# A change to a kernel

A Trainium2 kernel in raw Bass. Each change is traced through the code before it is run; then its result is given, and at the end why.

## The inputs

From the reference program:

~~~python
D_MODEL = 1024
BATCH = 1
SEQ = 512
DEPTH = 2
GRID_W = 64
CTX_LEN = 256
QBLK = 128
ROPE_THETA = 10000.0
EPS = 1e-6
POOL_GROUPS = 4
POOL_CH = 64
POOL_DIM = POOL_GROUPS * POOL_CH
POOL_WINDOWS = (2, 4, 8, 16)
HEAD_DIM = 64
GQA_HEADS = 12
GQA_KV_HEADS = 4
GQA_GROUP = GQA_HEADS // GQA_KV_HEADS
GQA_Q_DIM = GQA_HEADS * HEAD_DIM
GQA_KV_DIM = GQA_KV_HEADS * HEAD_DIM
L0_IN = POOL_DIM + GQA_Q_DIM + 2 * GQA_KV_DIM
L0_MIX = POOL_DIM + GQA_Q_DIM
MLA_HEADS = 8
MLA_NOPE = 64
MLA_ROPE = 32
MLA_QK = MLA_NOPE + MLA_ROPE
MLA_V = 64
MLA_Q_LORA = 384
MLA_KV_LORA = 256
NA_HEADS = 8
NA_HEAD_DIM = 64
NA_DIM = NA_HEADS * NA_HEAD_DIM
NA_ROWS = 8
NA_COLS = 16
L1_IN = MLA_Q_LORA + MLA_KV_LORA + MLA_ROPE + 3 * NA_DIM
L1_MIX = MLA_HEADS * MLA_V + NA_DIM
FFN_DIM = -(-8 * D_MODEL // (3 * 256)) * 256
DEPTH_2 = 1
N_HEADS = D_MODEL // HEAD_DIM
N_MOBA = N_HEADS // 4
N_FOX = (N_HEADS - N_MOBA) // 2
N_DIL = N_HEADS - N_MOBA - N_FOX
N_ALIBI = N_MOBA + N_DIL
def setup_inputs(seed=0):
    out = dict(first_inputs(seed))
    for name, value in second_inputs(seed + 1).items():
        if name != "x":
            out[name + "_2"] = value
    return out
def setup_inputs(seed=0):
    import zlib
    import numpy as np
    out = dict(_drawn_inputs(seed))
    spreads = {}
    factors = {'l0_norm_mix': 3.039,
     'l0_pool_scale': 3.076,
     'l0_q_gain': 8.0,
     'l0_k_gain': 8.0,
     'l1_norm_mix': 6.691,
     'l1_mla_q_a_gain': 8.0,
     'l1_mla_kv_a_gain': 4.081,
     'l1_mla_q_gain': 8.0,
     'l1_mla_k_gain': 8.0,
     'l1_na_q_gain': 8.0,
     'l1_na_k_gain': 8.0,
     'l1_na_rpb': 8.0,
     'attn_norm_2': 2.983,
     'q_gain_2': 6.324,
     'k_gain_2': 6.273,
     'out_gain_2': 37.494,
     'mlp_norm_2': 10.606}
    for name, (base, spread) in spreads.items():
        noise = np.random.default_rng([zlib.crc32(name.encode()), seed]).standard_normal(out[name].shape)
        drawn = base * np.exp(spread * noise) if base else spread * noise
        out[name] = jnp.asarray(drawn.astype(out[name].dtype))
    for name, factor in factors.items():
        out[name] = (out[name] * factor).astype(out[name].dtype)
    return out
~~~

## The kernel

This version passes the check below. Parts that the changes do not touch are left out, as marked.

~~~python
from contextlib import ExitStack
import numpy as np
import concourse.bass as bass
from concourse import mybir
ALU = mybir.AluOpType
ACT = mybir.ActivationFunctionType
F32 = mybir.dt.float32
F32R = mybir.dt.float32r
AX_X = mybir.AxisListType.X
P = 128
D = 1024
KD = D // P
TX, TC = 512, 256
T = TX + TC
# ... lines 15 to 31 left out
X_CTX = ((0, TX), (TX, TC))
# ... lines 33 to 35 left out
    mats = np.zeros((P, 7, P), np.float32)
# ... lines 37 to 56 left out
    rope = np.stack([np.cos(a0), np.sin(a0)], 1).astype(np.float32)
# ... lines 58 to 90 left out
def build(nc, A, out):
    with ExitStack() as ctx:
# ... lines 93 to 101 left out
        xT = sb("xT", [P, KD, T])
# ... lines 103 to 105 left out
        scr = sb("scr", [P, 8, T])
        sq, qr, tmp, rsb = (scr[:, 2 * i:2 * i + 2] for i in range(4))
        ssq = sb("ssq", [P, T])
        rt = sb("rt", [P, 2, TX])
        vreg = sb("vreg", [P, 2 * T])
        rope = sb("rope", [P, 2, TX])
        mats = sb("mats", [P, 6, P])
        qmask = sb("qmask", [12, 6])
        vrow = sb("vrow", [P, 2, P])
        vcol = sb("vcol", [P, 2, P])
        mod = sb("mod", [P, 2, 48, 2])
        amix = sb("amix", [P, 4, KD, 2])
# ... lines 118 to 120 left out
        poolw = sb("poolw", [P, 2, P])
        eps = sb("eps", [P, 1])
# ... lines 123 to 125 left out
        stat = sb("stat", [P, 4, 80])
        ss12 = sb("ss12", [P, 2, 3, 4])
        G = [ctx.enter_context(nc.psum_tensor(f"G{i}", [P, 1024], F32)) for i in range(4)]
        pad_dram = nc.dram_tensor("rpb_padded", (NAH * 15, 47), F32, kind="Internal").ap()
        hhi = big_a[:, 0:KD * T].rearrange("p (k t) -> p k t", k=KD)
        hlo = big_a[:, KD * T:].rearrange("p (k t) -> p k t", k=KD)
        ahi = big_b[:, 0:KD * T].rearrange("p (k t) -> p k t", k=KD)
        alo = big_b[:, KD * T:].rearrange("p (k t) -> p k t", k=KD)
        af, bf = plain_a[:], plain_b[:]
        def part(base, at, *dims):
            n = int(np.prod(dims))
            v = base[:, at:at + n]
            if len(dims) == 1:
                return v
            return v.rearrange("p (a b) -> p a b", a=dims[0])
        ident, ones_d, blk64, ones_q, ones_kv, rot64 = (mats[:, i, :] for i in range(6))
        halves = vrow[:, 0, :]
        q0T, k0T = part(bf, 0, 6, T), part(bf, 6 * T, 2, T)
        PB = 8 * T
        UPW = 8 + TX + 8 + 8 + TC + 8
        upad, ptmp = part(bf, PB, 2, UPW), part(bf, PB + 2 * UPW, 2, UPW)
# ... lines 147 to 179 left out
        rsm3 = rope[0:8, 1, :].rearrange("p (a b) -> p a b", a=4)
        sqg = [ssq[:, 0:TX], arow[:, 0, :]]
        nrm3 = part(bf, 4096, KD, TX)
        fhi = big_b[:, 0:4096].rearrange("p (k t) -> p k t", k=KD)
        flo = big_b[:, 4096:8192].rearrange("p (k t) -> p k t", k=KD)
# ... lines 185 to 191 stand in the diff
            def __init__(self, tiles):
                self.tiles = tiles
            def __getitem__(self, at):
# ... lines 195 to 221 left out
        gfree = [sem(f"gfree{i}") for i in range(4)]
        plan = {}
# ... lines 224 to 233 left out
        def plan_unit(key, split=True, n_dmas=1, r=None):
# ... lines 235 to 243 left out
        def plan_aux(key, group=None):
            if group is None:
                group = cnt["g"]
                cnt["g"] += 1
            plan[key] = (cnt["a"], group)
            cnt["a"] += 1
            return group
        def plan_ada(l, i):
            for q in range(4):
                plan_unit(("ada", l, i, q), split=False)
                if q:
# ... lines 255 to 267 stand in the diff
        def plan_inputs(st, units, vts, sums, two=(), ada=()):
            seq = []
            open_group = None
# ... lines 271 to 293 left out
        def item(s, dst, gain, n, mat, rope=False, raw_at=None, start=True, stop=True, members=None, parts=None):
# ... lines 295 to 297 left out
        at = 0
        for name, n in (("c", 8), ("c_ctx", 8), ("an2", 8), ("mn2", 8), ("pscale", 2), ("qa", 3), ("kva", 2),
                        ("og2", 8), ("q2", 8), ("k2", 8), ("q0", 1), ("k0", 1), ("nq", 1), ("nk", 1),
                        ("mq", 1), ("mk", 1)):
            VC[name] = at
            at += n
# ... lines 304 to 310 stand in the diff
        for i in range(2):
            S0[i] = item(i, k0T[:, i], vc("k0"), T, blk64, rope=True)
        for t, n in enumerate(L0_Q):
# ... lines 314 to 320 stand in the diff
        plan_aux(("pool", 0))
        plan_aux(("pool", 1))
        def plan_square(key, ada=()):
# ... lines 324 to 356 left out
        LAT_Q, LAT = 4, 10
# ... lines 358 to 489 left out
        FOX_TILES = [2, 3, 4]
        GROUPS3 = [(0, 3, 384), (3, 6, 384), (6, 8, 256)]
        FOX_AT = [0, 128, 384, 768]
# ... lines 493 to 536 left out
            if 3 <= n < PA3.n + 3:
                PA3.take(("pv", n - 3))
        PH = {}
# ... lines 540 to 546 stand in the diff
        stage_sems("in2", "fg", "cum")
        stage_sems("latent", "hi", "lo")
        stage_sems("lat", "wkv", "cos", "gain", "table", "krsq", "step", "square", "ss", "std", "tok", "vcopy")
        stage_sems("att2", "rpb0", "rpb1", "mask", "table")
        stage_sems("fin", "x", "copy", "out")
        BASE = {}
        def shared_sems(names, stages):
            for i, name in enumerate(names):
                s = sem(name)
                total = 0
                for st, counts in stages:
                    PH[st, name.split("_")[-1]] = s
                    BASE[st, name.split("_")[-1]] = total
                    total += counts[i]
# ... lines 561 to 565 left out
        shared_sems(("in_vcopy", "in_vdone", "in_square", "in_std", "in_normed", "in_rotated"),
                    [("in0", input_counts(S0, L0_V)), ("in1", input_counts(S1, range(4))),
                     ("in2", input_counts(S2, range(8)))])
        shared_sems(("pair_scores", "pair_max", "pair_prob", "pair_turned", "pair_pta", "pair_ptd", "pair_pv", "pair_ofree",
                     "pair_rs", "pair_rst", "pair_rsm", "pair_rb", "pair_nrm", "pair_hi", "pair_lo"),
                    [(C.st, (C.n, 2 * C.n, 2 * C.n, len(C.by), C.n_act, C.n_dve, C.n, len(C.use), C.tiles, C.tiles, C.tiles)
# ... lines 572 to 578 stand in the diff
        def when(what, count):
            return PH[what], count + BASE.get(what, 0)
        def product_of(key, j=0):
# ... lines 582 to 585 left out
        def auxiliary(key):
            return aux_done, plan[key][0] + 1
        def group_of(key):
            return plan[key][-1]
        def release(ins, key):
            return ins.then_inc(gfree[group_of(key) % 4], 1)
        def free(eng, key):
            eng.sem_inc(gfree[group_of(key) % 4], 1)
        def ps(key, n=T, rows=P):
            return G[group_of(key) % 4][0:rows, 0:n]
        block = ctx.enter_context(nc.Block())
        @block.sync
        def _(sp):
# ... lines 599 to 605 left out
            with nc.allow_non_contiguous_dma(reason="small vectors"):
# ... lines 607 to 611 left out
                for key, src in (("c", two("c", P)), ("c_ctx", rows_of("c_ctx"))):
                    sp.dma_start(vrow[VC[key]:VC[key] + KD, 1, :], src).then_inc(PH["set", "cond"], 16)
                for q in range(RING):
                    load_ada(0, 0, q)
                sp.dma_start(mats[:, 1:6], A["mats"][:, 1:6]).then_inc(PH["set", "mats"], 16)
# ... lines 617 to 623 left out
                    ins = sp.dma_start(raw[:, r % RING, 0:rows, at:at + width], src)
                    ins.then_inc(landed[r % RING], 16)
                    at += width
# ... lines 627 to 633 stand in the diff
                for n in range(len(cols)):
                    if n == 0 or n > len(ada_groups):
                        load(plan[st, "U", n][1], [(w[:, :, c:c + m], m) for c, m in cols[n]])
                    if n < len(ada_groups):
                        load(plan[st, "U", n + 1][1], [(w[:, :, c:c + m], m) for c, m in cols[n + 1]])
                        ada(*ada_groups[n])
# ... lines 640 to 651 left out
            def paired_rows(m):
                r = plan["wout", 0, m][1]
                cols = slice(P * m, P * m + P)
# ... lines 655 to 728 left out
            pool.tensor_copy(zpad[0:NAH * 15, 8:39], zrow[0:NAH * 15, ::-1]).then_inc(PH["set", "pad"], 1)
# ... lines 730 to 778 left out
            def link(ins):
                step[0] += 1
                ins.then_inc(PH["att3", "slope"], 1)
                pool.wait_ge(PH["att3", "slope"], step[0])
# ... lines 783 to 892 left out
        def _(act):
            n_split = cnt["u"]
            def upper(u, j=0):
                r = unit_ring[u]
                act.wait_ge(landed[r % RING], ring_total[r] + 16 * j)
                if u >= 2:
                    act.wait_ge(unit_done, u - 1 + 4 * j)
                act.activation(whi[:, u % 2], raw[:, r % RING], ACT.Copy).then_inc(hi_done, 1)
            chain = [0]
            def link(ins):
                chain[0] += 1
                ins.then_inc(act_step, 1)
                act.wait_ge(act_step, chain[0])
            def root_table():
                act.activation(spare[:], eps[:], ACT.Sqrt)
            def ada(l, i):
                act.wait_ge(*product_of(("ada", l, i, 3)))
                turn = i + 12 * l
                if turn >= 2:
                    act.wait_ge(*auxiliary(("adaT", (turn - 2) // 12, (turn - 2) % 12)))
                key = ("ada", l, i, 3)
                release(act.activation(arow[:, turn % 2, :], G[group_of(key) % 4][:, 0:512], ACT.Copy), key)
            def residual_square(i, m, n):
                act.wait_ge(*when((f"res{i}", "x"), m + 1))
                if m >= 2:
                    act.wait_ge(*when((f"res{i}", "ssq"), m - 1))
                act.activation(sq[:, m % 2, 0:n], xT[:, m, 0:n], ACT.Square).then_inc(PH[f"res{i}", "sq"], 1)
            def norm(i, ranges, shift):
                n = sum(r[1] for r in ranges)
                act.wait_ge(*auxiliary(("norm", i)))
                release(act.activation(rsb[:, 1, 0:n // P], ps(("norm", i), n // P), ACT.Sqrt, bias=eps[:, 0:1]),
                        ("norm", i))
                act.wait_ge(gfree[group_of(("norm", i)) % 4], group_of(("norm", i)) // 4 + 1)
                act.sem_inc(PH[f"norm{i}", "std"], 1)
                for k in range(KD):
                    act.wait_ge(*when((f"norm{i}", "tmp"), k + 1))
                    for q, (t0, w) in enumerate(ranges):
                        ins = act.activation(hhi[:, k, t0:t0 + w], tmp[:, k % 2, t0:t0 + w], ACT.Identity,
                                             bias=shift(k, q))
                    ins.then_inc(PH[f"norm{i}", "hi"], 1)
            def inputs(st, sums, vts, n_units, other, prefetch=True, ada_groups=()):
                vs = sorted(vts)
                done_std = 0
                for n in range(n_units + 1):
                    if n < n_units:
# ... lines 938 to 954 left out
                        if n in sums:
# ... lines 956 to 962 left out
                            order = it["parts"] or whole
# ... lines 964 to 968 left out
                            for out_at, (src_at,) in order(sq[:, s % 2, 0:w], (ps(key, w),)):
                                ins = act.activation(out_at, src_at, ACT.Square)
                            ins.then_inc(PH[st, "square"], 1)
                            act.wait_ge(*when((st, "square"), s + 1))
                            free(act, key)
                        if n in other:
# ... lines 975 to 981 stand in the diff
                        w = it["n"]
                        act.wait_ge(*auxiliary(key))
                        if done_std >= 2:
                            act.wait_ge(*when((st, "normed"), done_std - 1))
                        root = act.activation(rsb[:, done_std % 2, 0:w], ps(key, w), ACT.Sqrt, bias=eps[:, 0:1])
                        root.then_inc(PH[st, "std"], 1)
# ... lines 988 to 1002 left out
            def exponentials(C, n):
                if n >= C.n:
                    return
                for h in range(2):
# ... lines 1007 to 1009 left out
                    act.activation(p, p, ACT.Exp, bias=stat[:, 0, c:c + 1], scale=-1.0,
                                   accum_out=stat[:, 1, c:c + 1]).then_inc(PH[C.st, "prob"], 1)
# ... lines 1012 to 1148 left out
                                               sq[:, b // 2:b // 2 + 1, 0:n], ACT.Copy).then_inc(PH[sems, "hi"], 1)
# ... lines 1150 to 1162 left out
                                           sq[:, b % 2:b % 2 + 1, 0:n], ACT.Copy).then_inc(PH[sems, "hi"], 1)
# ... lines 1164 to 1183 left out
            act.dma_start(xtok[:, 0:4, :], A["x"].rearrange("a (t p) d -> p (a t) d", p=P)).then_inc(PH["set", "xload"], 16)
            act.dma_start(xtok[:, 4:6, :], A["ctx"].rearrange("a (t p) d -> p (a t) d", p=P)).then_inc(PH["set", "xload"], 16)
            act.wait_ge(*auxiliary("cond"))
            act.wait_ge(*when(("set", "cszero"), 1))
            act.activation(cs[:, :, 0], ps("cond")[:, 0:KD], ACT.Silu)
            act.activation(cs[:, :, 1], ps("cond")[:, KD:2 * KD], ACT.Silu).then_inc(PH["set", "silu"], 1)
            act.wait_ge(PH["set", "silu"], 1)
            free(act, "cond")
            with nc.allow_non_contiguous_dma(reason="small vectors"):
# ... lines 1193 to 1199 stand in the diff
                    act.dma_start(vrow[at:at + n, 0, :], rows_of(name)).then_inc(PH["set", "rows"], 16)
                    at += n
                for key, src in (("an2", two("attn_norm_2", P)),
# ... lines 1203 to 1209 left out
                for key, name in (("q0", "l0_q_gain"), ("k0", "l0_k_gain"), ("nq", "l1_na_q_gain"), ("nk", "l1_na_k_gain")):
                    for i in range(2):
                        act.dma_start(vrow[VC[key]:VC[key] + 1, 1, HD * i:HD * i + HD],
                                     A[name].rearrange("(a p) -> a p", a=1)).then_inc(PH["set", "rows"], 16)
# ... lines 1214 to 1236 stand in the diff
                    act.activation(upad[:, i, 8:8 + TX], g[:, 0:TX], ACT.Copy)
                    ins = act.activation(upad[:, i, 24 + TX:24 + T], g[:, TX:T], ACT.Copy)
                    release(ins, key)
                return f
            inputs("in0", S0, L0_V, 12, {n: pool_tile(i) for i, n in enumerate(L0_POOL)}, ada_groups=ADA_IN0)
            for i in range(2):
                key = ("pool", i)
                act.wait_ge(*auxiliary(key))
                act.activation(hhi[:, i, :], ps(key), ACT.Copy, scale=vc("pscale", i)).then_inc(PH["in0", "pooly"], 1)
# ... lines 1246 to 1300 left out
        def _(pe):
            def take_group(g):
                if g >= 4:
                    pe.wait_ge(gfree[g % 4], g // 4)
            def unit(key, rhi, rlo, ranges, k_tiles=KD, j=0, h_ready=None):
                u, r, g = plan[key]
                pe.wait_ge(raw_free[r % RING], r // RING + 1 + j)
                if g >= 4:
                    pe.wait_ge(gfree[g % 4], g // 4 + j)
                for k in range(k_tiles):
                    if h_ready is not None:
                        pe.wait_ge(*when(h_ready[:2], k + 1 + (h_ready[2] if len(h_ready) > 2 else 0)))
                    for t0, w in ranges:
                        o = G[g % 4][:, t0:t0 + w]
                        pe.matmul(o, whi[:, u % 2, k], rlo[:, k, t0:t0 + w], start=k == 0, stop=False)
# ... lines 1316 to 1322 stand in the diff
                    take_group(g)
                for at, k in enumerate(order):
                    if at >= after:
                        pe.wait_ge(*when(h_ready, at - after + 1))
                    for i, key in enumerate(keys):
                        u, _, g = plan[key]
                        for t0, w in ranges_of(i):
                            o = G[g % 4][:, t0:t0 + w]
                            pe.matmul(o, whi[:, u % 2, k], rhs[1][:, k, t0:t0 + w], start=at == 0, stop=False)
                            pe.matmul(o, wlo[:, u % 2, k], rhs[0][:, k, t0:t0 + w], start=False, stop=False)
# ... lines 1333 to 1338 stand in the diff
                for q in range(4):
                    r = plan["ada", l, i, q][1]
                    pe.wait_ge(landed[r % RING], ring_total[r])
                    w = raw[:, r % RING].rearrange("p (a b) c -> p a (b c)", a=2)
                    for k in range(2):
                        cg = 2 * (q % 2) + k
                        mm = pe.matmul(G[g % 4][32 * cg:32 * cg + 32, 0:512], cs[:, 2 * q + k, :], w[:, k],
                                       start=q < 2, stop=q >= 2)
                    mm.then_inc(raw_free[r % RING], 1)
            def ada_turn(l, i):
                a, g = plan["adaT", l, i]
                turn = i + 12 * l
                key = ("ada", l, i, 3)
                pe.wait_ge(gfree[group_of(key) % 4], group_of(key) // 4 + 1)
                pe.wait_ge(*when(("set", "adasel"), 1))
                take_group(g)
                for b in range(4):
                    mm = pe.matmul(G[g % 4][:, 2 * b:2 * b + 2], arow[:, turn % 2, P * b:P * b + P], adasel[:],
                                   start=True, stop=True)
                aux(mm)
            def latent_rows():
# ... lines 1360 to 1363 left out
                for n in range(LAT + 2):
                    if n < LAT:
# ... lines 1366 to 1371 left out
                        for k, w in enumerate(weights):
                            for t0 in range(0, width, 512):
                                t1 = min(t0 + 512, width)
                                mm = pe.matmul(G[g % 4][:, t0:t1], x[:, k], w[:, t0:t1], start=k == 0,
                                               stop=k == len(weights) - 1)
                        aux(mm)
                    if n >= 2:
# ... lines 1379 to 1381 left out
                        for h in range(MH):
                            mm = pe.transpose(G[g % 4][0:MQK, P * h:P * h + P], tokens_of(n - 2)[:, h], ident)
                        aux(mm)
            def latent_key_rows():
# ... lines 1386 to 1388 left out
                for t in range(6):
                    mm = pe.transpose(G[g % 4][:, MROPE * t:MROPE * t + MROPE], krbuf[HD:MQK, P * t:P * t + P],
                                      ident[HD:MQK, HD:MQK])
                aux(mm)
            def aux(mm):
                mm.then_inc(aux_done, 1)
            def norm(i, n):
                a, g = plan["norm", i]
                pe.wait_ge(*when((f"res{i}", "ssq"), KD))
                take_group(g)
                for t in range(n // P):
                    mm = pe.matmul(G[g % 4][:, t:t + 1], ssq[:, P * t:P * t + P], ones_d[:, 0:1], start=True, stop=True)
                aux(mm)
                a, g = plan["spread", i]
                take_group(g)
                pe.wait_ge(*when((f"norm{i}", "diag"), 1))
                for t0 in range(0, n, 512):
                    w = min(512, n - t0)
                    mm = pe.matmul(G[g % 4][:, t0:t0 + w], ones_d, rsb[:, 0, t0:t0 + w], start=True, stop=True)
                aux(mm)
# ... lines 1409 to 1423 stand in the diff
                    a, g = plan[st, op, n]
                    if op == "V":
                        i = vs.index(n)
                        pe.wait_ge(*when((st, "vcopy"), i + 1))
                        take_group(g)
                        tiles = 4 if st == "in2" else 6
                        for t in range(tiles):
                            mm = pe.transpose(G[g % 4][:, P * t:P * t + P], tmp[:, i % 2, P * t:P * t + P], ident)
                    elif op == "S":
# ... lines 1433 to 1436 left out
                        for t0 in range(0, it["n"], 512):
                            w = min(512, it["n"] - t0)
                            mm = pe.matmul(G[g % 4][:, t0:t0 + w], it["mat"], sq[:, it["s"] % 2, t0:t0 + w],
                                           start=it["start"], stop=it["stop"])
                    else:
# ... lines 1442 to 1447 stand in the diff
                for q in range(4):
                    uses = (g_done - q + 3) // 4
                    if uses > 0:
                        pe.wait_ge(gfree[q], uses)
# ... lines 1452 to 1455 left out
            def pair_scores(C, n):
# ... lines 1457 to 1461 left out
                for c in range(len(heads[0]["ks"])):
                    for h in range(2):
                        kt, c0, wk = heads[h]["ks"][c]
                        mm = pe.matmul(C.scores(n, h)[:, c0:c0 + wk], heads[h]["q"], kt, start=True, stop=True)
                mm.then_inc(PH[C.st, "scores"], 1)
            def pair_turn(C, n, g):
# ... lines 1468 to 1474 left out
                for i, (h, j) in enumerate(C.groups[n][g]):
                    at = 512 * (u % 2) + P * i
                    mm = pe.transpose(G[2][:, at:at + P], C.probs(n, h)[:, P * j:P * j + P], ident)
                mm.then_inc(PH[C.st, "turned"], 1)
            def pair_values(C, m):
# ... lines 1480 to 1487 left out
                for j in range(n_keys):
                    for h in range(2):
                        at = P * (n_keys * h + j)
                        mm = pe.matmul(o[HD * h:HD * h + HD, 0:P], heads[h]["vs"][j], C.turned(m)[:, at:at + P],
# ... lines 1492 to 1573 left out
            def ffn(l, chunks, ranges, h_ready):
                per = 4 if l == 2 else 2
                tiles = 0
                for c, (f0, nf) in enumerate(chunks):
# ... lines 1578 to 1589 left out
                    for b in range(4):
                        unit(("down", l, c, b), ahi, alo, ranges, k_tiles=nf, h_ready=first if b == 0 else None)
                    for b in range(4, 8):
                        unit(("down", l, c, b), ahi, alo, ranges, k_tiles=nf)
            pe.wait_ge(*when(("set", "cond"), 48))
# ... lines 1595 to 1620 stand in the diff
            for i in range(2):
                a, g = plan["pool", i]
                take_group(g)
                for t0, w in X_CTX:
                    mm = pe.matmul(G[g % 4][:, t0:t0 + w], poolw[:, i, :], dT[:, i, t0:t0 + w], start=True, stop=True)
# ... lines 1626 to 1670 left out
            for t in range(4):
                a, g = plan["xout", t]
                take_group(g)
                for m in range(KD):
                    mm = pe.transpose(G[g % 4][:, P * m:P * m + P], xT[:, m, P * t:P * t + P], ident)
                aux(mm)
        @block.vector
        def _(dve):
            dve_step = PH["set", "steps"]
            chain = [0]
            def mark(ins):
                chain[0] += 1
                return ins.then_inc(dve_step, 1)
            def link(ins):
                mark(ins)
                dve.wait_ge(dve_step, chain[0])
            def ada_columns(l, i):
                key = ("adaT", l, i)
                dve.wait_ge(*auxiliary(key))
                release(dve.tensor_tensor(mod[:, l, 4 * i:4 * i + 4, :], ps(key, 8).rearrange("p (a b) -> p a b", b=2),
                                          vcol[:, 0, 64 * l + 4 * i:64 * l + 4 * i + 4].rearrange("p (a b) -> p a b", b=1)
                                          .broadcast_to([P, 4, 2]), ALU.add), key)
            def modulation_gain(l, s):
                key = ("adaT", l, (24 * s + 15) // 4)
                dve.wait_ge(gfree[group_of(key) % 4], group_of(key) // 4 + 1)
                gains = vcol[:, 0, 64 * l + 48 + 8 * s:64 * l + 56 + 8 * s]
                link(dve.scalar_tensor_tensor(out=amix[:, 2 * l + s], in0=mod[:, l, 24 * s + 8:24 * s + 16, :], scalar=1.0,
                                              in1=gains.rearrange("p (a b) -> p a b", b=1).broadcast_to([P, KD, 2]),
                                              op0=ALU.add, op1=ALU.mult))
            def sum_squares(i, m, n):
                dve.wait_ge(*when((f"res{i}", "sq"), m + 1))
                if m == 0:
                    ins = dve.tensor_copy(ssq[:, 0:n], sq[:, 0, 0:n])
                else:
                    dve.wait_ge(*when((f"res{i}", "ssq"), m))
                    ins = dve.tensor_tensor(ssq[:, 0:n], ssq[:, 0:n], sq[:, m % 2, 0:n], ALU.add)
                ins.then_inc(PH[f"res{i}", "ssq"], 1)
            def norm(i, ranges, gain, shift):
# ... lines 1709 to 1719 left out
                inv = ps(("spread", i), n)
                for k in range(KD + 1):
                    if k < KD:
                        if k >= 2:
                            dve.wait_ge(*when((f"norm{i}", "h"), k - 1))
                        for q, (t0, w) in enumerate(ranges):
                            ins = dve.scalar_tensor_tensor(out=tmp[:, k % 2, t0:t0 + w], in0=xT[:, k, t0:t0 + w],
                                                           scalar=gain(k, q), in1=inv[:, t0:t0 + w],
                                                           op0=ALU.mult, op1=ALU.mult)
                        ins.then_inc(PH[f"norm{i}", "tmp"], 1)
                        if k == KD - 1:
                            dve.wait_ge(*when((f"norm{i}", "tmp"), KD))
                            free(dve, ("spread", i))
                    if k >= 1:
                        dve.wait_ge(*when((f"norm{i}", "hi"), k))
                        for q, (t0, w) in enumerate(ranges):
                            ins = dve.scalar_tensor_tensor(out=hlo[:, k - 1, t0:t0 + w], in0=tmp[:, (k - 1) % 2, t0:t0 + w],
                                                           scalar=shift(k - 1, q),
                                                           in1=hhi[:, k - 1, t0:t0 + w].bitcast(F32),
                                                           op0=ALU.add, op1=ALU.subtract)
                        ins.then_inc(PH[f"norm{i}", "h"], 1)
            def inputs(st, sums, vts, n_units, vdst, extra=None, ada_groups=()):
# ... lines 1742 to 1748 stand in the diff
                        dve.wait_ge(*auxiliary(key))
                        vdst(i, key)
                    if n - 1 in sums and sums[n - 1]["stop"]:
                        it, key = sums[n - 1], (st, "S", n - 1)
                        w = it["n"]
                        dve.wait_ge(*when((st, "std"), done + 1))
                        rs = rsb[:, done % 2, 0:w]
                        release(dve.reciprocal(rs, rs), key)
                        dve.wait_ge(gfree[group_of(key) % 4], group_of(key) // 4 + 1)
                        members = it["members"] or [(qr[:, it["s"] % 2, 0:w], it["dst"][:, 0:w], it["gain"])]
                        for src, dst, gain in members:
                            ins = dve.scalar_tensor_tensor(out=dst, in0=src, scalar=gain, in1=rs,
                                                           op0=ALU.mult, op1=ALU.mult)
                        ins.then_inc(PH[st, "normed"], 1)
                        done += 1
                    if n - 2 in sums and sums[n - 2]["rope"]:
                        it, key = sums[n - 2], (st, "R", n - 2)
                        dve.wait_ge(*auxiliary(key))
                        if rotated:
                            dve.wait_ge(*when((st, "rotated"), rotated))
                        rotated += 1
                        release(dve.tensor_tensor(rt[:, 0, :], ps(key, TX), rope[:, 1, :], ALU.mult), key)
                        link(dve.tensor_tensor(rt[:, 1, :], it["dst"][:, 0:TX], rope[:, 0, :], ALU.mult))
                        dve.wait_ge(gfree[group_of(key) % 4], group_of(key) // 4 + 1)
                        dve.tensor_tensor(it["dst"][:, 0:TX], rt[:, 1, :], rt[:, 0, :],
                                          ALU.add).then_inc(PH[st, "rotated"], 1)
                    if extra and n in extra:
                        extra[n]()
            def pair_evacuate(C, n):
# ... lines 1778 to 1782 left out
                for h in range(2):
                    c = 2 * n + h
                    bias = C.units[n]["heads"][h]["bias"]
                    if bias is None:
                        ins = dve.tensor_scalar(C.probs(n, h), C.scores(n, h), -1.0, None, ALU.mult, ALU.min,
                                                accum_out=stat[:, 0, c:c + 1])
                    else:
                        ins = dve.tensor_tensor_reduce(C.probs(n, h), C.scores(n, h), bias, -1.0, 3.0e38, ALU.add, ALU.min,
                                                       accum_out=stat[:, 0, c:c + 1])
# ... lines 1792 to 1849 left out
            def rotated_rows(t, x, cos, sin):
                dve.tensor_tensor(t[0], x, cos, ALU.mult)
                for half in range(2):
                    ins = dve.tensor_tensor(rope_half(t[1], half), rope_half(x, 1 - half), rope_half(sin, half), ALU.mult)
# ... lines 1854 to 2003 left out
            def residual(key, m, ranges, gate, j=0, dyn=False):
                g = group_of(key) % 4
                for q, (t0, w) in enumerate(ranges):
                    x = xT[:, bass.ds(j * 4 + m, 1), t0:t0 + w] if dyn else xT[:, m:m + 1, t0:t0 + w]
                    src = G[g][:, t0:t0 + w].rearrange("p (a t) -> p a t", a=1)
                    if gate is None:
                        ins = dve.tensor_tensor(x, src, x, ALU.add)
                    else:
                        ins = dve.scalar_tensor_tensor(out=x, in0=src, scalar=gate(m, q, j, dyn), in1=x,
# ... lines 2013 to 2033 left out
            def ffn(l, chunks, ranges, gate, last_i):
# ... lines 2035 to 2037 left out
                for c, (f0, nf) in enumerate(chunks):
# ... lines 2039 to 2056 left out
                            dve.wait_ge(*when((sems, "hi"), t + 1 + 2 * j))
# ... lines 2058 to 2067 left out
                            dve.wait_ge(*when((sems, "hi"), t + 1 + 4 * j))
# ... lines 2069 to 2080 left out
                    else:
                        with dve.Fori(0, 2) as j:
                            for b in range(4):
                                key = ("down", l, c, b)
                                dve.wait_ge(*product_of(key, j))
                                residual(key, b, ranges, gate, j, dyn=True).then_inc(gfree[group_of(key) % 4], 1)
            mark(dve.memset(eps[:], EPS))
            dve.wait_ge(*when(("set", "cond"), 48))
            dve.tensor_reduce(adasel[:], ident.rearrange("p (a b) -> p b a", b=32)[:, 0:2, :], AX_X,
                              ALU.add).then_inc(PH["set", "adasel"], 1)
            dve.wait_ge(*when(("set", "cond"), 48))
# ... lines 2092 to 2097 stand in the diff
            dve.tensor_copy(vcol[:, 1, 0:VROWS2], ps("vec")[:, P:P + VROWS2]).then_inc(PH["set", "cols"], 1)
            dve.wait_ge(*when(("set", "cols"), 1))
            mark(dve.memset(vcol[HD:MQK, 1, VC["mq"]:VC["mk"] + 1], 1.0))
            dve.wait_ge(dve_step, chain[0])
            scaled = ((VC["q2"], 8, HD), (VC["q0"], 1, HD), (VC["nq"], 1, HD), (VC["mq"], 1, MQK))
            for c0, w, d in scaled:
                ins = mark(dve.tensor_scalar(vcol[:, 1, c0:c0 + w], vcol[:, 1, c0:c0 + w], float(d) ** -0.5, None, ALU.mult))
# ... lines 2105 to 2128 stand in the diff
                dve.wait_ge(gfree[group_of(key) % 4], group_of(key) // 4 + 1)
                dve.sem_inc(PH["in0", "vdone"], 1)
            inputs("in0", S0, L0_V, 12, v0_tile, None, ADA_IN0)
            for i in range(2):
                key = ("pool", i)
                dve.wait_ge(*when(("in0", "pooly"), i + 1))
                ins = dve.scalar_tensor_tensor(out=hlo[:, i, :], in0=ps(key), scalar=vc("pscale", i),
# ... lines 2136 to 2203 left out
~~~

## The check

Each version is built for the chip and then run in the instruction-level simulator with its race detector on. The run must end, and the outputs must be finite and agree with the reference within bounds. A version can fail by a data race, a semaphore race, a deadlock, NaN or inf, wrong values, a read of memory that it has not written, or a refusal by the build. The simulator fills memory that was never written with NaN and refuses most reads of bytes that still belong to an earlier tile.

## Change 1, to the kernel above

~~~diff
--- before.py
+++ after.py
@@ -185,7 +185,7 @@
         gsig = part(vreg, 0, 3, TX)
         cum = rope[:, 0, :]
         lsig = rope[:, 1, :]
-        xtok = part(af, 0, 6, D)
+        xtok, xn = part(af, 0, 6, D), part(bf, 0, KD, T)
         ostage = part(af, 0, 4, D)
         zpad, zrow = part(bf, 0, 47), part(bf, 128, 31)
         class Tiles:
@@ -255,13 +255,15 @@
                     cnt["g"] -= 1
                     plan["ada", l, i, q] = plan["ada", l, i, q][:2] + (cnt["g"] - 1,)
         plan_aux("cond")
-        XIN_AFTER = ((0, 1), (2, 3, 4), (5, 6, 7), ())
-        for i in range(4):
+        XIN_AFTER = ((0, 1, 2, 3), (4, 5), (6, 7))
+        for i in range(3):
             plan_ada(0, i)
             plan_aux(("adaT", 0, i - 1) if i else "vec")
+            if i == 1:
+                plan_aux(("spread", 0))
             for m in XIN_AFTER[i]:
                 plan_aux(("xin", m))
-        plan_aux(("adaT", 0, 3))
+        plan_aux(("adaT", 0, 2))
         def plan_norm(n):
             plan_aux(("norm", n))
             plan_aux(("spread", n))
@@ -304,7 +306,6 @@
         VROWS2 = at
         def vc(name, i=0):
             return vcol[:, 1, VC[name] + i:VC[name] + i + 1]
-        plan_norm(0)
         S0, L0_Q, L0_POOL, L0_V = {}, range(4, 10), (2, 3), (10, 11)
         L0_COLS = {0: [(1024, 128)], 1: [(1152, 128)], 2: [(0, 128)], 3: [(128, 128)],
                    10: [(1280, 128)], 11: [(1408, 128)]}
@@ -314,7 +315,8 @@
             a = 6 * (t // 3) + t % 3
             L0_COLS[n] = [(256 + HD * a, HD), (256 + HD * (a + 3), HD)]
             S0[n] = item(2 + t, q0T[:, t], vc("q0"), T, blk64, rope=True)
-        ADA_IN0 = [(0, 4 + i) for i in range(8)]
+        LAST_GAIN = (0, 3)
+        ADA_IN0 = [LAST_GAIN] + [(0, 4 + i) for i in range(8)]
         ADA_WOUT0 = [(1, i) for i in range(7)]
         ADA_DOWN0 = [None] + [(1, 7 + i) for i in range(5)]
         plan_inputs("in0", L0_COLS, L0_V, S0, two=L0_Q, ada=ADA_IN0)
@@ -540,7 +542,7 @@
         def stage_sems(st, *names):
             for n in names:
                 PH[st, n] = sem(f"{st}_{n}")
-        stage_sems("set", "cond", "tables", "zero", "rows", "cols", "xload", "padrow", "pad", "poolw", "poolz",
+        stage_sems("set", "xact", "gain", "rest", "xnorm", "cond", "tables", "zero", "rows", "cols", "xload", "padrow", "pad", "poolw", "poolz",
                    "silu", "b", "icnt", "band", "steps", "mats", "cszero", "adasel", "halves", "tri")
         stage_sems("in0", "pooling", "pooled", "pooly", "pooldone")
         stage_sems("in1", "kr")
@@ -572,7 +574,7 @@
                       + (C.tiles * len(C.spread),) * 2 + n_split) for C, n_split in ((PA0, (12, 12)), (PA1, (0, 0)), (PA2, (4, 4)), (PA3, (8, 8)))])
         stage_sems("att3", "slope", "foxtab", "cumrow", "foxrow", "rowfree", "square", "added", "gsum", "gcopy", "gstd",
                    "gdiag", "gspread", "scaled", "gated", "slopetab")
-        shared_sems(("res_x", "res_sq", "res_ssq"), [(f"res{i}", (KD,) * 3) for i in range(6)])
+        shared_sems(("res_x", "res_sq", "res_ssq"), [("res0", (4, 0, 0))] + [(f"res{i}", (KD,) * 3) for i in range(1, 6)])
         shared_sems(("norm_std", "norm_diag", "norm_tmp", "norm_hi", "norm_h"), [(f"norm{i}", (1, 1, KD, KD, KD)) for i in range(6)])
         shared_sems(("ffn_act", "ffn_prod", "ffn_hi", "ffn_lo"),
                     [(f"ffn{i}", (n // P,) * 4) for i, n in enumerate((FFN, FFN, FF2))])
@@ -627,7 +629,7 @@
             def ada(l, i):
                 for q in range(4):
                     load_ada(l, i, q)
-            for i in range(1, 4):
+            for i in range(1, 3):
                 ada(0, i)
             def inputs(st, name, cols, ada_groups=()):
                 w = columns(name) if len(A[name].shape) == 2 else A[name].rearrange("a (k p) n -> p (a k) n", p=P)
@@ -975,7 +977,7 @@
                             other[n](key)
                         if ada_groups:
                             next_upper(key, prefetch or n + 2 < n_units)
-                        if n < len(ada_groups):
+                        if n < len(ada_groups) and ada_groups[n] != LAST_GAIN:
                             ada(*ada_groups[n])
                     if n - 1 in sums and sums[n - 1]["stop"]:
                         it, key = sums[n - 1], (st, "S", n - 1)
@@ -1193,7 +1195,6 @@
                 def rows_of(name, width=P):
                     return A[name].rearrange("(a p) -> a p", p=width)
                 two = lambda name, w: A[name].rearrange("a (b p) -> (a b) p", p=w)
-                act.dma_start(rope[:], A["rope"][:, 0:2]).then_inc(PH["set", "tables"], 16)
                 at = 0
                 for name in ("l0_ada_b", "l0_norm_mix", "l0_norm_ffn", "l1_ada_b", "l1_norm_mix", "l1_norm_ffn"):
                     n = A[name].shape[0] // P
@@ -1214,23 +1215,49 @@
                 for key, name in (("mq", "l1_mla_q_gain"), ("mk", "l1_mla_k_gain")):
                     act.dma_start(vrow[VC[key]:VC[key] + 1, 1, 0:HD],
                                  A[name].rearrange("(a p) -> a p", a=1)[:, 0:HD]).then_inc(PH["set", "rows"], 16)
+            root_table()
+            act.wait_ge(*when(("set", "xload"), 32))
+            for t in range(6):
+                ins = act.activation(scr[:, 0:2].rearrange("p a b -> p (a b)")[:, 0:D], xtok[:, t, :], ACT.Square,
+                                     accum_out=stat[:, 2, t:t + 1])
+            ins.then_inc(PH["set", "rest"], 1)
+            act.wait_ge(*when(("set", "rest"), 1))
+            act.activation(rsb[:, 1, 0:6], stat[:, 2, 0:6], ACT.Sqrt, bias=eps[:, 0:1],
+                           scale=1.0 / D).then_inc(PH["norm0", "std"], 1)
+            ada(0, 0)
+            act.wait_ge(*auxiliary("vec"))
+            act.dma_start(halves[0:12], A["mats"][0:12, 6]).then_inc(PH["set", "halves"], 16)
+            for i in (1, 2):
+                ada(0, i)
+                for m in XIN_AFTER[i]:
+                    key = ("xin", m)
+                    act.wait_ge(*auxiliary(key))
+                    release(act.activation(xT[:, m, :], ps(key), ACT.Copy), key)
+                    act.wait_ge(gfree[group_of(key) % 4], group_of(key) // 4 + 1)
+                    act.sem_inc(PH["set", "xact"], 1)
+            upper(0)
+            upper(1)
+            def first_norm(k):
+                act.wait_ge(*when(("set", "xnorm"), k + 1))
+                for q, (t0, w) in enumerate(X_CTX):
+                    ins = act.activation(hhi[:, k, t0:t0 + w], xn[:, k, t0:t0 + w], ACT.Identity,
+                                         bias=mod[:, 0, k, q:q + 1], scale=amix[:, 0, k, q:q + 1])
+                ins.then_inc(PH["norm0", "hi"], 1)
+            act.wait_ge(*when(("set", "gain"), 1))
+            for k in range(4):
+                first_norm(k)
+            ada(*LAST_GAIN)
+            act.wait_ge(*when(("set", "gain"), 2))
+            for k in range(4, KD):
+                first_norm(k)
+            with nc.allow_non_contiguous_dma(reason="small vectors"):
+                act.dma_start(rope[:], A["rope"][:, 0:2]).then_inc(PH["set", "tables"], 16)
                 act.dma_start(dT, A["icnt"]).then_inc(PH["set", "icnt"], 16)
                 act.dma_start(bfox[:], A["b_forget_2"].rearrange("a b -> b a")).then_inc(PH["set", "b"], 16)
                 act.wait_ge(*when(("set", "poolz"), 1))
                 for g in range(4):
                     o = HD * (g % 2)
                     act.dma_start(poolw[o:o + HD, g // 2, o:o + HD], A["l0_pool_w"][g]).then_inc(PH["set", "poolw"], 16)
-            for i in range(4):
-                ada(0, i)
-                if i == 0:
-                    act.wait_ge(*auxiliary("vec"))
-                    act.dma_start(halves[0:12], A["mats"][0:12, 6]).then_inc(PH["set", "halves"], 16)
-                for m in XIN_AFTER[i]:
-                    residual_square(0, m, T)
-            root_table()
-            upper(0)
-            upper(1)
-            norm(0, X_CTX, lambda k, q: mod[:, 0, k, q:q + 1])
             def pool_tile(i):
                 def f(key):
                     g = ps(key)
@@ -1316,7 +1343,7 @@
                         pe.matmul(o, wlo[:, u % 2, k], rhi[:, k, t0:t0 + w], start=False, stop=False)
                         mm = pe.matmul(o, whi[:, u % 2, k], rhi[:, k, t0:t0 + w], start=False, stop=k == k_tiles - 1)
                 mm.then_inc(unit_done, 1)
-            def first_units(keys, ranges_of, h_ready, rhs=(hhi, hlo), order=range(KD), after=0):
+            def first_units(keys, ranges_of, h_ready, rhs=(hhi, hlo), order=range(KD), after=0, between={}):
                 for key in keys:
                     _, r, g = plan[key]
                     pe.wait_ge(raw_free[r % RING], r // RING + 1)
@@ -1333,6 +1360,8 @@
                             mm = pe.matmul(o, whi[:, u % 2, k], rhs[0][:, k, t0:t0 + w], start=False, stop=at == KD - 1)
                         if at == KD - 1:
                             mm.then_inc(unit_done, 1)
+                    if at in between:
+                        between[at]()
             def ada(l, i):
                 g = plan["ada", l, i, 0][2]
                 take_group(g)
@@ -1409,15 +1438,14 @@
             def inputs(st, sums, vts, rhs, n_units, ranges_of, h_ready=None):
                 vs = sorted(vts)
                 for op, n in plan[st, "seq"]:
-                    if op == "A":
-                        ada(*n)
-                        continue
-                    if op == "AT":
-                        ada_turn(*n)
+                    if op in ("A", "AT"):
+                        if n != LAST_GAIN:
+                            (ada if op == "A" else ada_turn)(*n)
                         continue
                     if op == "U":
                         if n == 0:
-                            first_units([(st, "U", 0), (st, "U", 1)], ranges_of, h_ready)
+                            late = {1: lambda: ada(*LAST_GAIN), 2: lambda: ada_turn(*LAST_GAIN)} if st == "in0" else {}
+                            first_units([(st, "U", 0), (st, "U", 1)], ranges_of, h_ready, between=late)
                         elif n > 1:
                             unit((st, "U", n), rhs[0], rhs[1], ranges_of(n))
                         continue
@@ -1442,6 +1470,7 @@
                         it = sums[n]
                         pe.wait_ge(*when((st, "normed"), normed_before(sums, it["s"] + 1)))
                         take_group(g)
+                        pe.wait_ge(*when(("set", "mats"), 16))
                         mm = pe.matmul(G[g % 4][:, 0:TX], rot64, it["dst"][:, 0:TX], start=True, stop=True)
                     aux(mm)
             def all_groups(g_done):
@@ -1595,26 +1624,31 @@
             a, g = plan["cond"]
             aux(pe.transpose(G[g % 4][:, 0:2 * KD], vrow[0:2 * KD, 1, :], ident[0:2 * KD, 0:2 * KD]))
             pe.wait_ge(*when(("set", "silu"), 1))
-            for i in range(4):
+            for i in range(3):
                 ada(0, i)
                 if i:
                     ada_turn(0, i - 1)
                 else:
-                    pe.wait_ge(*when(("set", "tables"), 16))
                     pe.wait_ge(*when(("set", "rows"), 16 * 24))
                     a, g = plan["vec"]
                     pe.transpose(G[g % 4][:, 0:P], vrow[:, 0, :], ident)
                     aux(pe.transpose(G[g % 4][:, P:P + VROWS2], vrow[0:VROWS2, 1, :], ident[0:VROWS2, 0:VROWS2]))
                     pe.wait_ge(*when(("set", "xload"), 32))
+                if i == 1:
+                    a, g = plan["spread", 0]
+                    pe.wait_ge(*when(("set", "mats"), 16))
+                    pe.wait_ge(*when(("norm0", "diag"), 1))
+                    take_group(g)
+                    for t0, w in X_CTX:
+                        mm = pe.matmul(G[g % 4][:, t0:t0 + w], ones_d, rsb[:, 0, t0:t0 + w], start=True, stop=True)
+                    aux(mm)
                 for m in XIN_AFTER[i]:
                     a, g = plan["xin", m]
                     take_group(g)
                     for t in range(6):
                         mm = pe.transpose(G[g % 4][:, P * t:P * t + P], xtok[:, t, P * m:P * m + P], ident)
                     aux(mm)
-            pe.wait_ge(*when(("set", "mats"), 16))
-            ada_turn(0, 3)
-            norm(0, T)
+            ada_turn(0, 2)
             inputs("in0", S0, L0_V, (hhi, hlo), 12, lambda n: X_CTX, h_ready=("norm0", "h"))
             pe.wait_ge(*when(("in0", "pooled"), 1))
             pe.wait_ge(*when(("set", "poolw"), 64))
@@ -1742,7 +1776,7 @@
                 vs = sorted(vts)
                 done = rotated = 0
                 for n in range(1, n_units + 2):
-                    if n - 1 < len(ada_groups):
+                    if n - 1 < len(ada_groups) and ada_groups[n - 1] != LAST_GAIN:
                         ada_columns(*ada_groups[n - 1])
                     if n - 1 in vts:
                         key, i = (st, "V", n - 1), vs.index(n - 1)
@@ -2092,6 +2126,7 @@
             mark(dve.tensor_reduce(qmask[:], ident[0:12, 0:12].rearrange("p (a b) -> p a b", b=2), AX_X, ALU.add))
             mark(dve.memset(zero8[:], 0.0))
             mark(dve.memset(stat[:], 0.0))
+            mark(dve.memset(upad[:], 0.0))
             dve.wait_ge(*auxiliary("vec"))
             link(dve.tensor_copy(vcol[:, 0, :], ps("vec")[:, 0:P]))
             key = "vec"
@@ -2105,24 +2140,56 @@
             dve.wait_ge(dve_step, chain[0])
             dve.sem_inc(PH["set", "cols"], 1)
             free(dve, "vec")
-            for i in range(4):
-                if i:
-                    ada_columns(0, i - 1)
-                for m in XIN_AFTER[i]:
-                    key = ("xin", m)
-                    dve.wait_ge(*auxiliary(key))
-                    dve.tensor_copy(xT[:, m, :], ps(key)).then_inc(PH["res0", "x"], 1)
-                    dve.wait_ge(*when(("res0", "x"), m + 1))
-                    free(dve, key)
-                    if m >= 1:
-                        sum_squares(0, m - 1, T)
-            sum_squares(0, KD - 1, T)
-            ada_columns(0, 3)
-            modulation_gain(0, 0)
-            with nc.allow_non_contiguous_dma(reason="edges"):
-                mark(dve.memset(upad[:], 0.0))
+            for m in XIN_AFTER[0]:
+                key = ("xin", m)
+                dve.wait_ge(*auxiliary(key))
+                dve.tensor_copy(xT[:, m, :], ps(key)).then_inc(PH["res0", "x"], 1)
+                dve.wait_ge(*when(("res0", "x"), m + 1))
+                free(dve, key)
+            dve.wait_ge(*when(("norm0", "std"), 1))
+            link(dve.reciprocal(rsb[:, 1, 8:14], rsb[:, 1, 0:6]))
+            dve.scalar_tensor_tensor(out=rsb[:, 0, 0:T].rearrange("p (a b) -> p a b", b=P),
+                                     in0=ident.rearrange("p (a b) -> p a b", a=1).broadcast_to([P, 6, P]), scalar=float(D),
+                                     in1=rsb[:, 1, 8:14].rearrange("p (a b) -> p a b", b=1).broadcast_to([P, 6, P]),
+                                     op0=ALU.mult, op1=ALU.mult).then_inc(PH["norm0", "diag"], 1)
+            ada_columns(0, 0)
+            key = ("spread", 0)
+            dve.wait_ge(*auxiliary(key))
+            release(dve.tensor_copy(ssq[:], ps(key)), key)
+            dve.wait_ge(gfree[group_of(key) % 4], group_of(key) // 4 + 1)
+            dve.wait_ge(*when(("set", "padrow"), 32))
+            for m in range(KD):
+                if m == 4:
+                    ada_columns(0, 1)
+                if m >= 4:
+                    dve.wait_ge(*when(("set", "xact"), m - 3))
+                dve.tensor_tensor(xn[:, m, :], xT[:, m, :], ssq[:], ALU.mult).then_inc(PH["set", "xnorm"], 1)
+            def first_gain(i):
+                ada_columns(0, i)
+                key, ks = ("adaT", 0, i), slice(4 * (i - 2), 4 * (i - 2) + 4)
+                dve.wait_ge(gfree[group_of(key) % 4], group_of(key) // 4 + 1)
+                gains = vcol[:, 0, 48:56][:, ks].rearrange("p (a b) -> p a b", b=1).broadcast_to([P, 4, 2])
+                dve.scalar_tensor_tensor(out=amix[:, 0, ks], in0=mod[:, 0, 8:16][:, ks], scalar=1.0, in1=gains,
+                                         op0=ALU.add, op1=ALU.mult).then_inc(PH["set", "gain"], 1)
+                dve.wait_ge(*when(("set", "gain"), i - 1))
+            def first_norm(k0):
+                for k in range(k0, k0 + 4):
+                    if k >= 2:
+                        dve.wait_ge(*when(("norm0", "h"), k - 1))
+                    for q, (t0, w) in enumerate(X_CTX):
+                        ins = dve.tensor_scalar(tmp[:, k % 2, t0:t0 + w], xn[:, k, t0:t0 + w], amix[:, 0, k, q:q + 1],
+                                                mod[:, 0, k, q:q + 1], ALU.mult, ALU.add)
+                    ins.then_inc(PH["norm0", "tmp"], 1)
+                    dve.wait_ge(*when(("norm0", "tmp"), k + 1))
+                    dve.wait_ge(*when(("norm0", "hi"), k + 1))
+                    dve.tensor_tensor(hlo[:, k, :], tmp[:, k % 2, :], hhi[:, k, :].bitcast(F32),
+                                      ALU.subtract).then_inc(PH["norm0", "h"], 1)
+            dve.wait_ge(*when(("set", "xnorm"), KD))
+            first_gain(2)
+            first_norm(0)
+            first_gain(3)
+            first_norm(4)
             dve.wait_ge(dve_step, chain[0])
-            norm(0, X_CTX, lambda k, q: amix[:, 0, k, q:q + 1], lambda k, q: mod[:, 0, k, q:q + 1])
             def v0_tile(i, key):
                 dst = v0[:, :, P * i:P * i + P]
                 release(dve.tensor_copy(dst, ps(key).rearrange("p (a b) -> p a b", a=6)), key)
~~~

### Trace

1. Hunks in order:
- `xn` is added at bf 0.
- The plan has three early ada turns, `spread` 0 after turn 1's adaT, and xin as (0..3), (4,5), (6,7).
- `plan_norm(0)` goes and `LAST_GAIN` (0,3) joins `ADA_IN0`.
- Semaphores `xact`, `gain`, `rest`, `xnorm` are added, and the res0 counts become (4,0,0).
- SP issues ada 1..2 early.
- ACT skips LAST_GAIN in `inputs`, moves the `rope` DMA late, squares token rows into `stat[:, 2]`, and does its own first norm.
- PE gets `between`, loses the `tables` wait, and waits `mats` at R and at spread.
- DVE moves the `upad` memset up and does diag, `xn`, gains, `tmp` and `hlo`.

2. Space: does `xn` touch `upad`? `xn` covers bf 0..6143, since 8*768 = 6144, and `PB = 8 * T` = 6144, so `upad` starts just behind. It overlaps `q0T`/`k0T`, which DVE writes in in0 only after its `hi` waits reached 8, and ACT has then read every `xn` row. `zpad` and `zrow` lie under `xn`; DVE waits `padrow` 32 before writing. The increments of `padrow` are left out.

3. Groups: cond 0, ada0 1, vec 2, xin0..3 3..6, ada1 7, adaT0 8, spread 9, xin4 10, xin5 11, ada2 12, adaT1 13, xin6 14, xin7 15, adaT2 16. xin1 (4) needs cond's release, xin2 (5) ada0's, xin3 (6) vec's, ada1 (7) xin0's. xin6 (14) needs xin4's release by ACT, and adaT2 (16) needs ada2's by ACT. ACT's order ada1, xin4, xin5, ada2, xin6, xin7 matches. DVE takes vec, xin0..3, diag, adaT0, spread, adaT1, adaT2. No cycle appears.

4. Diagonal: ACT increments `norm0 std` after the root; DVE takes the reciprocal into `rsb[:, 1, 8:14]` with `link`, then writes diag = D * ident / std. `ones_d` spreads it. The factor D implies that `ones_d` holds 1/D; its values are left out, and the root uses `scale=1.0 / D`, so the product is consistent. `xT` 0..3 is DVE's own with waits; 4..7 is ACT's with `xact` m-3 = 1..4.

5. Gains: mod columns 0..7 are the shifts (ada 0,1), 8..11 come with ada 2, and 12..15 with ada 3. `first_gain(2)` uses slice 0:4 and `first_gain(3)` slice 4:8. ACT waits gain 1, then 2. Before gain 2, PE issues ada(0,3) at k index 1, which needs h 2, and DVE reaches 2 after ACT's hi 2. ACT copies the rows after its k = 3, and PE's `ada_turn` at index 2 follows. For ACT, turn 3 waits adaT(0,1), already done. No deadlock. `tmp[:, k % 2]` reuse waits h k-1.

6. Does every reader of `rope` still wait for its DMA? Formerly ACT issued it first of its small vectors and PE had `pe.wait_ge(*when(("set", "tables"), 16))` before vec; DVE, waiting for vec, inherited the order. That wait is removed. The DMA is now issued after ACT's first norm. PE's R branch gained `pe.wait_ge(*when(("set", "mats"), 16))`, which is another semaphore, filled by an SP DMA. No printed line in DVE's `inputs`, PE's R branch or ACT's part waits `tables`. Being issued earlier on ACT's queue does not finish a DMA: the Trainium skill's DMA page says only the full 16 of its completion semaphore means that the data has landed. The DMA write and the DVE read are therefore unordered.

7. Is the `stat` memset ordered with the new accumulator writes? DVE does `mark(dve.memset(stat[:], 0.0))` after waiting `cond` 48. ACT now writes `accum_out=stat[:, 2, t:t + 1]` for t = 0..5. ACT's waits before it are auxiliary cond, `cszero` 1, `silu` 1 and `xload` 32. PE's cond transpose waits only an SP DMA. `cszero` is not incremented on DVE's printed setup lines, which are shown without a gap from the eps memset to the vec wait; its producer is left out. `xload` is two DMAs. ACT's wait for `vec` stands after the squares, and even `vec` does not involve DVE. Two engines write the same bytes with nothing printed between them.

8. The same gap holds for `eps`. `root_table()` reads `eps[:]`, written by `mark(dve.memset(eps[:], EPS))`. Before the change ACT reached this read after `residual_square`, whose wait on `res0 x` came from DVE after the memset, and after an adaT that hung on `adasel`. Both stood in front of the table load; now neither does. The first Sqrt with `bias=eps[:, 0:1]` has the same exposure. The Trainium skill says the engines are independent and ordered only by semaphores.

9. `upad` memset moved: `mark` counts it and `dve.wait_ge(dve_step, chain[0])` follows, so ACT's pool tiles, which come after DVE's `hi` handshakes, see it finished. `icnt` and `poolw` moved late as well; PE still waits `poolw` 64. The wait on `icnt` is in omitted lines.

10. Weighing: planning, groups and arithmetic hold. Three orderings are lost: eps read, stat memset against accumulator, and rope load against its reader. Timing may leave the values correct, since the memsets run early and the rope load is short, so unwritten data is less likely to be met than an unordered pair reported by the race detector. The eps/stat pair comes first. Only an omitted wait in ACT's or another queue's early lines could rescue it, and the rope pair would need another. A data race is the forecast.

Verdict before the run: it fails with a data race (chance of passing: 13 in 100).

### Result

The version failed with a data race.

~~~text
RaceCondition: Single-core race (core 0)
READ(eps) without proper synchronization with prior op WRITE(eps) which is DVE instruction #1, but this READ is only synchronized with DVE instructions through #0.
Prior Instruction I-16581 : DVE Memset out=[dt.float32@eps_set:[[1, 128], [1, 1]]] mode=Const constant=897988541  update:S[set_steps]++1
Current Instruction I-1868 : ACT Activation out=[dt.float32@spare_set:[[1, 128], [1, 1]]] in=[dt.float32@eps_set:[[1, 128], [1, 1]], 0, 1, 0] func=ActivationFunctionType.Sqrt 
~~~

## Trying a fix

Step 8 found this fault: `root_table()` is the message's ACT read of `eps`, unordered with DVE's memset #1. Steps 7 and 6 name the same slip at `stat` and `rope`. One ACT wait for `set_steps` 4 covers both memsets; DVE must also wait for `tables` 16.

~~~diff
--- before.py
+++ after.py
@@ -1216,4 +1216,6 @@
                     act.dma_start(vrow[VC[key]:VC[key] + 1, 1, 0:HD],
                                  A[name].rearrange("(a p) -> a p", a=1)[:, 0:HD]).then_inc(PH["set", "rows"], 16)
+            root_table_after = 4
+            act.wait_ge(*when(("set", "steps"), root_table_after))
             root_table()
             act.wait_ge(*when(("set", "xload"), 32))
@@ -1802,4 +1804,5 @@
                             dve.wait_ge(*when((st, "rotated"), rotated))
                         rotated += 1
+                        dve.wait_ge(*when(("set", "tables"), 16))
                         release(dve.tensor_tensor(rt[:, 0, :], ps(key, TX), rope[:, 1, :], ALU.mult), key)
                         link(dve.tensor_tensor(rt[:, 1, :], it["dst"][:, 0:TX], rope[:, 0, :], ALU.mult))
~~~

DVE's first four marks are `eps`, `qmask`, `zero8` and `stat`, so count 4 covers both memsets. They need only `cond` 48, so no cycle arises, and the later marks follow on the same engine. The `rope` DMA is issued before ACT enters `inputs`, so its wait ends. The remaining risk is a further lost ordering in left-out lines, such as `padrow` for `xn` or readers that inherited order from `tables`. Chance of passing: 68 in 100.

The patched version failed with a data race.

~~~text
RaceCondition: Single-core race (core 0)
WRITE(scr) without proper synchronization with prior op WRITE(scr) which is Activation instruction #30, but this WRITE is only synchronized with Activation instructions through #4.
Prior Instruction I-1871 : ACT Activation wait:S[set_xload]>=32 out=[dt.float32@scr_set:[[6144, 128], [1, 1024]], dt.float32@stat_set+160:[[320, 128], [1, 1]]] in=[dt.float32@plain_a_49_set:[[12288, 128], [1, 1024]], 0, 1, 0] func=ActivationFunctionType.Square 
Current Instruction I-1872 : ACT Activation out=[dt.float32@scr_set:[[6144, 128], [1, 1024]], dt.float32@stat_set+161:[[320, 128], [1, 1]]] in=[dt.float32@plain_a_49_set+1024:[[12288, 128], [1, 1024]], 0, 1, 0] func=ActivationFunctionType.Square 
~~~

### A second try, on top of the first

The run shows the first cause was right: the `eps` report is gone, and another race that it hid now shows. Six Square activations in the loop `for t in range(6)` all write the same output, `scr:[[6144, 128], [1, 1024]]`. The message pairs the prior one, Activation instruction #30 with accumulator `stat_set+160` (t = 0), with the current one, `stat_set+161` (t = 1); the current one is synchronized only through #4. The accumulator columns differ, but the 1024 scratch elements are the same. Change 1 added the loop with one increment of `rest`, after the last tile, so nothing orders its own successive writes. A repair has to give the writes separate slots or order each write after the one before. An increment and a wait per tile do that within the same bytes, whereas separate slots would claim all 6144 elements of `scr`, whose other early users are partly left out.

~~~diff
--- before.py
+++ after.py
@@ -1223,6 +1223,6 @@
                 ins = act.activation(scr[:, 0:2].rearrange("p a b -> p (a b)")[:, 0:D], xtok[:, t, :], ACT.Square,
                                      accum_out=stat[:, 2, t:t + 1])
-            ins.then_inc(PH["set", "rest"], 1)
-            act.wait_ge(*when(("set", "rest"), 1))
+                ins.then_inc(PH["set", "rest"], 1)
+                act.wait_ge(*when(("set", "rest"), t + 1))
             act.activation(rsb[:, 1, 0:6], stat[:, 2, 0:6], ACT.Sqrt, bias=eps[:, 0:1],
                            scale=1.0 / D).then_inc(PH["norm0", "std"], 1)
~~~

`rest` now climbs from 1 to 6 and ACT waits for each value before it overwrites the scratch; the last wait, 6, still precedes the Sqrt that reads `stat`. Only these printed lines use `rest`, and the increments come from ACT itself, so neither a deadlock nor a miscount is expected. The other new same-engine reuses, `tmp`, `ssq`, `amix` and `rsb`, have waits. A further ordering lost in left-out lines remains the risk. Chance of passing: 70 in 100.

The patched version passed the check.

The run confirms that the two added waits on ScalarE clear both reported races; the patched version was not run on a chip. The `stat` part of the first wait and the `tables` wait were never tested alone, so no run shows either to be necessary. The patch keeps the early norm. The wait for `set_steps` gives the reads of `eps` an order that they lacked. The waits per tile before the last one only order successive writes to scratch that no printed line reads; in the printed lines they change no value and serve only to satisfy the check.

## Why change 1 failed

The deciding rule, that engines are ordered only through semaphores, is in the Trainium skill's architecture page, which calls unsynchronised access a real hazard. Before the change, `residual_square(0, m, T)` protected the table load by its wait for `res0 x`.

The named read only fills `spare`, whose other uses are not printed. The same gap also left the first real root, with `bias=eps[:, 0:1]`, and the `stat` accumulators unordered, so wrong values on a chip are possible. That was not run.

The second race is within one engine. For these ScalarE writes the check does not take program order as proof that an earlier write has landed: the overlapping later write needs a wait on an increment that covers the earlier one. Before the change no such loop existed; `residual_square` alternated two halves of `sq` and waited for `res0 ssq` before reusing one. The squares' scratch output is not read in the printed lines, only their `stat` sums are, so this overlap by itself need not change a value.

The trace in hindsight. Step 8 decided the first failure, naming the exact read, writer and lost `res0 x` wait. The first message also bears on the doubt of steps 7 and 10 for `stat`: at `root_table()` ACT is ordered with DVE only through #0, the `stat` memset comes later than #1, and the one wait between that read and the squares is for `xload`, which ACT's own DMAs fill. That pair was therefore unordered too, although no run reported it, and the patched version's count of 4 orders it. The `rope` pair of step 6 was not reached by the failing runs, and the patched version waits for `tables` before the reader, so it remains untested. A wait in the left-out lines could already order that pair. Steps 2, 4, 7 and 9 leaned on left-out lines for `padrow`, `ones_d`, `cszero` and `icnt`; the passing run reports nothing against them. The trace did not examine the six squares, which share one scratch output. The second run showed that the check objects to that reuse, and the third that a wait per tile satisfies it.

To carry over. When an activation or a DMA is moved to another place on its queue, list the buffers that it reads or writes, constants and accumulators included, and find, for each one that another engine or a DMA also writes or reads, a semaphore wait that still orders the two accesses, where at least one of them is a write, after the old blocks are removed. Then check any loop that the change adds for scratch that one engine writes again without a wait.
